# A change to a kernel

A Trainium2 kernel in Tile for eight cores. Each change is traced through the code before it is run; then its result is given, and at the end why.

## The inputs

From the reference program:

~~~python
D_MODEL = 2048
BATCH = 1
SEQ = 512
DEPTH = 1
S5_WIDTH = D_MODEL // 4
S5_GROUP = 16
S5_GROUPS = S5_WIDTH // S5_GROUP
S5_STATE = 64
S5_DT_MIN = 1e-3
S5_DT_MAX = 1e-1
POOL_WIDTH = D_MODEL // 4
POOL_WINDOWS = (2, 4, 8, 16)
POOL_NGROUPS = len(POOL_WINDOWS)
POOL_GROUP = POOL_WIDTH // POOL_NGROUPS
GLA_HEADS = 4
GLA_V_WIDTH = D_MODEL // 2
GLA_K_WIDTH = GLA_V_WIDTH // 2
GLA_DK = GLA_K_WIDTH // GLA_HEADS
GLA_DV = GLA_V_WIDTH // GLA_HEADS
GLA_GATE_RANK = 16
GLA_TAU = 16.0
GLA_CHUNK = 64
MIX_WIDTH = S5_WIDTH + POOL_WIDTH + GLA_V_WIDTH
IN_SPLITS = (S5_WIDTH, POOL_WIDTH, GLA_K_WIDTH, GLA_K_WIDTH, GLA_V_WIDTH, GLA_GATE_RANK, GLA_V_WIDTH)
IN_WIDTH = sum(IN_SPLITS)
D_FF = 5632
CONV_WIDTH = 3
PLE_DIM = 256
EPS = 1e-6
kernel_name = "hymba_s5_pool_gla_hybrid"
~~~

The reference program's inputs, by name, type and shape, before any split over the cores:

~~~text
x: bfloat16 [1, 512, 2048]
p: bfloat16 [1, 1, 512, 256]
norm_mix_w: bfloat16 [1, 2048]
w_in: bfloat16 [1, 2048, 4112]
s5_a_re: bfloat16 [1, 32, 64]
s5_a_im: bfloat16 [1, 32, 64]
s5_log_dt: bfloat16 [1, 32]
s5_b_re: bfloat16 [1, 32, 64, 16]
s5_b_im: bfloat16 [1, 32, 64, 16]
s5_c_re: bfloat16 [1, 32, 16, 64]
s5_c_im: bfloat16 [1, 32, 16, 64]
s5_d: bfloat16 [1, 512]
s5_w_glu: bfloat16 [1, 512, 512]
s5_b_glu: bfloat16 [1, 512]
pool_w: bfloat16 [1, 4, 128, 128]
pool_scale: bfloat16 [1, 512]
gla_w_a2: bfloat16 [1, 16, 512]
gla_b_a: bfloat16 [1, 512]
gla_norm_w: bfloat16 [1, 256]
w_out: bfloat16 [1, 2048, 2048]
norm_ffn_w: bfloat16 [1, 2048]
w_up: bfloat16 [1, 2048, 11264]
conv_w: bfloat16 [1, 3, 5632]
conv_b: bfloat16 [1, 5632]
w_down: bfloat16 [1, 5632, 2048]
norm_ple_w: bfloat16 [1, 2048]
w_ple: bfloat16 [1, 256, 2048]
w_pg: bfloat16 [1, 2048, 2048]
final_norm_w: bfloat16 [2048]
~~~

## The kernel

This version passes the check below. Parts that the changes do not touch are left out, as marked.

~~~python
import math
import ml_dtypes
import numpy as np
import concourse.bass as bass
from concourse import mybir
ALL = ("core_a", "core_b", "hbm")
HEAD = ("core_a", "core_b")
GROUPS = [list(range(8))]
BF = mybir.dt.bfloat16
F32 = mybir.dt.float32
I32 = mybir.dt.int32
U16 = mybir.dt.uint16
# ... lines 13 to 66 left out
    mult = np.concatenate([np.arange(7, -1, -1), np.arange(1, 9), [0.5], 8.0 * np.arange(1, 65)]).astype(np.float32)
# ... lines 68 to 81 left out
def kernel(tc, ins, outs):
    nc = tc.nc
    V, A, P, T = nc.vector, nc.scalar, nc.gpsimd, nc.tensor
# ... lines 85 to 92 left out
    S = nc.sync
    LE, TS = "natural_log_exp_and_others", "silu_and_others"
    with (
        tc.sbuf_pool(name="w", bufs=1) as wp,
        tc.sbuf_pool(name="s", bufs=1) as sp,
        tc.psum_pool(name="ps", bufs=1) as pp,
    ):
        def acc(name, shape=(128, 512), dt=F32):
            return pp.tile(list(shape), dt, name=name, tag="acc", bufs=5)
        def mix(name, shape=(128, 512), dt=F32):
            return pp.tile(list(shape), dt, name=name, tag="mix", bufs=3)
        def tmp(name, shape, dt=F32, bufs=1, tag=None):
# ... lines 105 to 115 stand in the diff
            xtt = [wp.tile([128, 2, D], BF, name=f"xt{h}", tag=f"M{h}") for h in range(2)]
            xt = [xtt[i // 2][:, i % 2, :] for i in range(4)]
            win = wp.tile([128, 16, 656], BF, name="win", tag="R1")
            wsrc = ins["w_in"][0].rearrange("(k p) n -> p k n", p=128)
            head = pid // 2
            def load_win(dst, off, n, pieces):
                st = 16 // pieces
                for i in range(pieces):
                    ks = slice(st * i, st * i + st)
                    s_ = wsrc[:, ks, bass.ds(off, n)] if not isinstance(off, int) else wsrc[:, ks, off:off + n]
                    S.dma_start(out=win[:, ks, dst:dst + n], in_=s_)
            for i in range(2):
                for c in range(2):
                    S.dma_start(out=xt[i][:, 1024 * c:1024 * c + 1024], in_=xin[128 * i:128 * i + 128, 1024 * c:1024 * c + 1024])
# ... lines 130 to 133 left out
            cr = tmp("crep", [64, 512], BF, tag="mmsg", bufs=2)
            cst = wp.tile([128, 896], BF, name="cst")
            for i in range(4):
                ks = slice(4 * i, 4 * i + 4)
                if i == 2:
                    S.dma_start(out=vrc[0:1, :], in_=ins["gla_norm_w"][:, :])
                    S.dma_start(out=vrc[1:2, :], in_=ins["gla_b_a"][:, :])
                    S.dma_start(out=vrc[2:3, 0:64], in_=ins["s5_b_glu"][:, :])
                    S.dma_start(out=vrc[3:4, 0:64], in_=ins["s5_d"][:, :])
                    S.dma_start(out=ce[:], in_=dram_ce[:, 0:960])
                    S.dma_start(out=wa2[:], in_=ins["gla_w_a2"][0])
                    S.dma_start(out=cr[:], in_=dram_ce[:, 960:1472])
                S.dma_start(out=win[:, ks, 384:448], in_=wsrc[:, ks, bass.ds(pid * 64, 64)])
                S.dma_start(out=win[:, ks, 448:512], in_=wsrc[:, ks, bass.ds(512 + pid * 64, 64)])
            load_win(640, 3072, 16, 1)
            load_win(512, 2048 + pid * 128, 128, 4)
            S.dma_start(out=cst[:], in_=dram_cs[:, :])
# ... lines 151 to 153 left out
            S.dma_start(out=xt[2], in_=xin[256:384, :])
            S.dma_start(out=xt[3], in_=xin[384:512, :])
# ... lines 156 to 184 left out
            poolc = wp.tile([128, 20], F32, name="poolc")
            P.dma_start(out=poolc[:], in_=dram_pool[bass.ds(pidp, 1), :, :].rearrange("o p f -> (o p) f"))
            wglu = wp.tile([64, 8, 64], BF, name="wglu")
            P.dma_start(out=wglu[:], in_=ins["s5_w_glu"][0].rearrange("(r p) c -> p r c", p=64))
            def row(r, n, src):
                S.dma_start(out=vrb[r:r + n, 0:src.shape[-1]], in_=src)
# ... lines 191 to 198 left out
            def wload(out, in_):
                ins = S.dma_start(out=out, in_=in_).ins
                if len(queue) >= 3:
                    tc.add_manual_dep(ins, queue[-3].name, mybir.DependencyInfo(mybir.DependencyClass.Sync, mybir.DependencyReason.DATA), reason="load depth")
                queue.append(ins)
            plw = wp.tile([128, 4, 128], BF, name="plw")
            wload(out=plw[:], in_=ins["pool_w"][0].rearrange("g c d -> c g d"))
# ... lines 206 to 219 left out
            for j in range(3):
                wdt = (256, 256, 192)[j]
                v = wup[:, 8192 * j:8192 * j + 32 * wdt].rearrange("p (k n) -> p k n", k=16)
                wupv.append(v)
# ... lines 224 to 236 left out
            def run(*gens):
                live = list(gens)
                while live:
                    for g in list(live):
                        if next(g, "end") == "end":
                            live.remove(g)
            def rsqrt_pool(out, ss, n, inv):
                v = tmp("rq_v", [128, 4])
                V.tensor_scalar(v[:, 0:n], ss, inv, EPS, ALU.mult, ALU.add)
                P.tensor_tensor(out, v[:, 0:n], neghalf.to_broadcast([128, n]), ALU.pow)
            def rsqrt_steps(out, ss, n, inv):
                v = tmp("rn_v", [128, 8])
                V.tensor_scalar(v[:, 0:n], ss, inv, EPS, ALU.mult, ALU.add)
# ... lines 250 to 256 left out
                for it in range(2):
                    a = tmp("rn_a", [128, 8], bufs=2)
# ... lines 259 to 262 left out
                    if it < 1:
                        y2 = tmp("rn_y", [128, 8], bufs=2)
# ... lines 265 to 267 left out
                    V.scalar_tensor_tensor(o, a[:, 0:n], 1.5, y, ALU.add, ALU.mult)
                    yield
                    y = o
            def rsqrt_dve(out, ss, n, inv):
                run(rsqrt_steps(out, ss, n, inv))
# ... lines 273 to 283 left out
            def bcast_mm(name, rs):
                ps = mix(name + "_ps")
                for t in range(2):
                    dg = tmp("bc_dg", [128, 128], bufs=2)
# ... lines 288 to 290 left out
            def bcast_ev(name, ps):
                out = tmp(name, [128, 256], tag={"rshb1": "g_m"}.get(name))
                (V.tensor_copy if name == "rsxb0" else A.copy)(out[:], ps[:, 0:256])
                return out
            def bcast_tokens(name, rs):
                return bcast_ev(name, bcast_mm(name, rs))
            xTT = wp.tile([128, 20, 512], BF, name="xTT", tag="WD")
            xT = [xTT[:, 0:16, 256 * h:256 * h + 256] for h in range(2)]
            xsq = xTT[:, 16:20, :].rearrange("p a b -> p (a b)")
            rsx = [wp.tile([128, 2], F32, name=f"rsx{h}") for h in range(2)]
            ssx = [wp.tile([128, 2], F32, name=f"ssx{h}") for h in range(2)]
            rsxb = {}
            xtp = {}
            def head_of(g, n):
                for _ in range(n):
                    next(g, None)
                    yield
# ... lines 308 to 317 left out
            def xevac_v(h, kg, c):
                n = c.stop - c.start
                V.tensor_tensor(xT[h][:, 4 * kg:4 * kg + 4, c], xtp[h, kg][:, :, c], vA[:, 4 * kg:4 * kg + 4].unsqueeze(2).to_broadcast([128, 4, n]), ALU.mult)
            def xevac_p(h, kg):
                P.tensor_tensor(xT[h][:, 4 * kg:4 * kg + 4, :], xtp[h, kg][:], vA[:, 4 * kg:4 * kg + 4].unsqueeze(2).to_broadcast([128, 4, 256]), ALU.mult)
            def xevac_a(h, kg, ks=range(4)):
                for k in ks:
                    A.activation(xT[h][:, 4 * kg + k, :], xtp[h, kg][:, k, :], AF.Copy, scale=vA[:, 4 * kg + k:4 * kg + k + 1])
# ... lines 326 to 341 left out
            dvid = tmp("dvid", [128, 4, 128], tag="ygg")
# ... lines 343 to 353 left out
            def bc(ap, n):
                return ap.unsqueeze(2).to_broadcast([128, 4, n])
            def red(dst, src, k):
                V.tensor_scalar(k, src, 1.0 / (2 * math.pi), 12582912.0, ALU.mult, ALU.add)
                V.tensor_scalar(k, k, 12582912.0, None, ALU.subtract)
                V.scalar_tensor_tensor(dst, k, -6.28125, src, ALU.mult, ALU.add)
                V.scalar_tensor_tensor(dst, k, -(2 * math.pi - 6.28125), dst, ALU.mult, ALU.add)
                V.tensor_scalar(dst, dst, 3.1415925, -3.1415925, ALU.min, ALU.max)
            def outer(e, dst, a, pa, b, pb, op):
                sh = [128, 4, 8, 16]
                o = 0 if e is V else 2
                u1, u2 = out_t[:, o], out_t[:, o + 1]
                e.tensor_tensor(u1, a.unsqueeze(2).to_broadcast(sh), pa.unsqueeze(3).to_broadcast(sh), ALU.mult)
                e.tensor_tensor(u2, b.unsqueeze(2).to_broadcast(sh), pb.unsqueeze(3).to_broadcast(sh), ALU.mult)
# ... lines 368 to 372 left out
            def rsxb_make(h):
                rsxb[h] = bcast_tokens(f"rsxb{h}", rsx[h])
# ... lines 375 to 382 left out
            def tables_pre():
# ... lines 384 to 386 left out
                V.tensor_tensor(den, den, t1, ALU.add)
# ... lines 388 to 399 left out
            def tables_em():
                e2, em = sm["e2"], sm["em"]
                V.tensor_scalar(e2, em, -1.0, 1.0, ALU.mult, ALU.add)
                V.reciprocal(e2, e2)
                V.scalar_tensor_tensor(em, em, 2.0, e2, ALU.mult, ALU.mult)
                V.tensor_scalar(sm["r1"], em, 1.0, None, ALU.add)
            def tables_f():
# ... lines 407 to 412 left out
                V.tensor_tensor(NN[:, 0], t3, t2, ALU.add)
                V.tensor_tensor(pim, md["rp"], sn[:, :, 0:16], ALU.mult)
                V.tensor_tensor(P1[:], NN, A1.unsqueeze(1).to_broadcast([128, 2, 4]), ALU.mult)
                V.tensor_tensor(P2[:, 1], NN[:, 0], A2n, ALU.mult)
                V.tensor_tensor(pre, md["rp"], cs[:, :, 0:16], ALU.mult)
                V.tensor_tensor(FF2[:], P1[:], P2[:], ALU.add)
                sh = [128, 2, 4, 16]
                V.tensor_tensor(XY[:], ZZ[:], FF2[:, 0].unsqueeze(1).unsqueeze(3).to_broadcast(sh), ALU.mult)
                V.tensor_tensor(ZS[:], ZS[:], FF2[:, 1].unsqueeze(1).unsqueeze(3).to_broadcast(sh), ALU.mult)
                V.tensor_tensor(XY[:], XY[:], ZS[:], ALU.add)
# ... lines 423 to 426 left out
            def hT_part(i, eng):
# ... lines 428 to 431 left out
                (A.copy if eng is A else V.tensor_copy)(hT[:, i, :, :], ps[:])
            def tz_part():
# ... lines 434 to 437 left out
                V.tensor_tensor(tz[:], dvid[:], tps[:], ALU.add)
# ... lines 439 to 442 left out
            zp = wp.tile([128, 16 + 512], F32, name="zp")
# ... lines 444 to 446 left out
            P.memset(zp[64:128, 0:16], 0.0)
            hbg = wp.tile([64, 1], F32, name="hbg")
            mg = [wp.tile([128, 8, 516], U16, name=f"mg{h}", tag=f"M{h}") for h in range(2)]
            hg = [wp.tile([128, 2, 8, 258], U16, name=f"hg{h}", tag=("M2", "M0")[h]) for h in range(2)]
# ... lines 451 to 462 left out
            def win_part(h, nm, k0=0, k1=16):
# ... lines 464 to 469 left out
                    for k in range(k0, k1):
                        for t in range(2):
                            mm(ps[:, t, :], xT[h][:, k, 128 * t:128 * t + 128], win[:, k, 512:656], k == 0 and t == 0, k == 15, **NB)
                elif nm == "kq":
                    ps = acc(f"pkq{h}", [128, 2, 256])
                    for i in (1, 0):
                        for k in range(16):
                            mm(ps[:, i, :], win[:, k, 128 * i:128 * i + 128], xT[h][:, k, :], k == 0, k == 15)
                else:
                    ps = acc(f"pr{h}", [128, 256])
                    for k in range(16):
# ... lines 481 to 486 stand in the diff
                V.tensor_tensor(zp[64:128, 16 + 256 * h:272 + 256 * h], pz["sp", h][64:128, :], rsxb[h][64:128, :], ALU.mult)
                zt["ub", h] = ub
            def evac_vg(h):
                glt = tmp("glt", [128, 2, 16], BF, bufs=2)
                vb = tmp("vb", [128, 2, 128], BF, bufs=2)
                for t in range(2):
                    V.tensor_scalar(glt[:, t, :], pz["vg", h][:, t, 128:144], rsx[h][:, t:t + 1], None, ALU.mult)
                for t in range(2):
                    A.activation(vb[:, t, :], pz["vg", h][:, t, 0:128], AF.Copy, scale=rsx[h][:, t:t + 1])
                zt["glt", h], zt["vb", h] = glt, vb
            def gate(h):
# ... lines 498 to 509 left out
                e_ = tmp("g_e", [128, 256])
                m_ = tmp("g_m", [128, 256])
                A.activation(e_[:], lps[:], AF.Abs, bias=ba)
                V.tensor_scalar(m_[:], lps[:], ba, 0.0, ALU.add, ALU.min)
                yield
                A.activation(e_[:], e_[:], AF.Exp, scale=-1.0)
                A.activation(e_[:], e_[:], AF.Ln, bias=1.0)
                yield
                V.tensor_tensor(m_[:], m_[:], e_[:], ALU.subtract)
                b_ = tmp("g_b", [128, 256])
                V.tensor_tensor_scan(b_[:], reset, m_[:], 0.0, ALU.mult, ALU.add)
# ... lines 521 to 525 left out
                V.tensor_tensor(el[:].rearrange("p (c t) -> p c t", c=4), b4, b4[:, :, 63:64].to_broadcast([128, 4, 64]), ALU.subtract)
                A.activation(en[:], b_[:], AF.Exp, scale=-1.0 / 16)
                A.activation(eb[:], b_[:], AF.Exp, scale=1.0 / 16)
                A.activation(el[:], el[:], AF.Exp, scale=-1.0 / 16)
# ... lines 530 to 532 left out
            def s5(h):
# ... lines 534 to 556 left out
                V.tensor_tensor(g1[:], g1[:], g2[:], ALU.add)
                yield
                for g in range(4):
                    init = 0.0 if h == 0 else vst[:, g, j0 - 1:j0]
                    V.tensor_tensor_scan(vst[:, g, j0:j0 + 32], r8[:, g:g + 1].to_broadcast([128, 32]), g1[:, g, :], init, ALU.mult, ALU.add)
# ... lines 562 to 574 left out
                V.tensor_scalar(sq_[:], sq_[:], 0.044715, 1.0, ALU.mult, ALU.add)
# ... lines 576 to 579 left out
                yield
                A.activation(sq_[:], sq_[:], AF.Ln, bias=1.0)
                A.activation(sq_[:], sq_[:], AF.Exp, scale=-1.0)
                y2 = tmp("y2", [128, 4, 32], BF)
                V.tensor_tensor(y2[:], yps[:], sq_[:], ALU.mult)
                yield
                bps = mix(f"bps{h}", [64, 8, 32])
                for t in range(8):
                    for g in range(4):
                        o = 48 - 16 * g
                        mm(bps[:, t, :], bstrip[:, t, o:o + 64], y2[:, g, :], g == 0, g == 3)
# ... lines 591 to 621 stand in the diff
                kd = tmp("kd", [128, 256], BF)
                kk = tmp("kk", [128, 256], BF)
                ks = tmp("ks", [128, 256])
                V.tensor_tensor(ks[:], pz["kq", h][:, 1, :], rsxb[h][:], ALU.mult)
                V.tensor_tensor(kk[:], ks[:], el[:], ALU.mult)
                V.tensor_tensor(kd[:], ks[:], en[:], ALU.mult)
                zt["k", h] = (kd, kk)
                yield
                kps = mix(f"kps{h}", [128, 2, 128], BF)
                for t in range(2):
                    T.transpose(kps[:, t, :], kk[:, 128 * t:128 * t + 128], ident)
                yield
                kkT = tmp("kkT", [128, 2, 128], BF)
                A.copy(kkT[:], kps[:])
                zt["kT", h] = kkT
                yield
            def gla_q(h):
                qd = tmp("qd", [128, 256], BF)
                qs = tmp("qs", [128, 256])
                V.tensor_tensor(qs[:], pz["kq", h][:, 0, :], rsxb[h][:], ALU.mult)
                V.scalar_tensor_tensor(qd[:], qs[:], 128.0 ** -0.5, zt["e", h][0][:], ALU.mult, ALU.mult)
                zt["gla", h] = (qd, zt["k", h][0], zt["kT", h])
                yield
            def gla_a(h):
                eb, en, el = zt["e", h]
                qd, kd, kkT = zt["gla", h]
                vb = zt["vb", h]
                vps_ = [mix(f"kvp{h}_{e}", [128, 2, 128]) for e in range(2)]
                for c in range(4):
                    t, o = c // 2, 64 * (c % 2)
                    mm(vps_[c % 2][:, t, :], kkT[o:o + 64, t, :], vb[o:o + 64, t, :], True, True)
                sps = mix(f"sps{h}", [128, 2, 128])
                scT = tmp("scT", [128, 2, 128], BF)
                for t in range(2):
                    mm(sps[:, t, :], kd[:, 128 * t:128 * t + 128], qd[:, 128 * t:128 * t + 128], True, True)
                yield
                zt["sb", h] = []
                for c in range(4):
                    if h + c > 0:
                        sb = tmp("sb", [128, 128], BF, bufs=4)
                        A.copy(sb[:], Sstt[:, c % 2, :])
                        zt["sb", h].append((c, sb))
                    if h == 0 or c < 3:
                        V.scalar_tensor_tensor(Sstt[:, 1 - c % 2, :], Sstt[:, c % 2, :], eb[:, 64 * c + 63:64 * c + 64], vps_[c % 2][:, c // 2, :], ALU.mult, ALU.add)
                    if c == 0:
                        V.tensor_tensor(scT[:], sps[:], gmask.unsqueeze(1).to_broadcast([128, 2, 128]), ALU.mult)
                    yield
                zt["scT", h] = scT
            def gla_silu(h):
                A.activation(zt["sr", h][:], zt["sr", h][:], AF.Silu)
            def gla_r(h):
                sr = tmp("sr", [128, 256])
                V.tensor_tensor(sr[:], pz["r", h][:], rsxb[h][:], ALU.mult)
                zt["sr", h] = sr
            def gla_b(h, msg):
                qd, vb, scT = zt["gla", h][0], zt["vb", h], zt["scT", h]
                ops = mix(f"ops{h}", [128, 256])
                for t in range(2):
                    mm(ops[:, 128 * t:128 * t + 128], vb[:, t, :], scT[:, t, :], t == 0, False, **NB)
                for c, sb in zt["sb", h]:
                    mm(ops[:, 64 * c:64 * c + 64], sb[:], qd[:, 64 * c:64 * c + 64], False, c == 3, **NB)
                osq = tmp("osq", [128, 256], BF)
                A.activation(osq[:], ops[:], AF.Square)
                V.scalar_tensor_tensor(msg[:, 0:256], ops[:], vC[:, 0:1], zt["sr", h][:], ALU.mult, ALU.mult)
                yield
                qps = mix(f"qps{h}", [128, 2])
                for t in range(2):
                    mm(qps[:, t:t + 1], osq[:, 128 * t:128 * t + 128], ones_b[:], True, True)
                V.tensor_copy(msg[:, 512:516].bitcast(F32), qps[:])
                yield
            def glu(h, msg, msgr):
                yg, yh = zt["y", h]
                lup = mix(f"lup{h}", [64, 256])
                for r in range(8):
                    mm(lup[:], wglu[:, r, :], yg[:, r, :], r == 0, r == 7)
                yield
                gt = tmp("gt", [64, 256], tag="ks")
                A.activation(gt[:], lup[:], AF.Tanh, bias=hbg[:], scale=0.5)
                yield
                V.scalar_tensor_tensor(msg[0:64, 256:512], gt[:], 1.0, yh[:], ALU.add, ALU.mult)
                allgather(mg[h][:], msgr[:])
                yield
            def pool_scale():
                P.tensor_tensor(wopool[:], wopool[:], vB[:, 35:39].unsqueeze(2).to_broadcast([128, 4, 256]), ALU.mult)
            plT = wp.tile([128, 4, 128], BF, name="plT")
            def pool_t():
                pps = mix("pps", [128, 4, 128], BF)
                for g in range(4):
                    T.transpose(pps[:, g, :], plw[:, g, :], ident)
                A.copy(plT[:], pps[:])
            def pool_w(r2, eng):
                ps = mix(f"wps{r2}", [128, 2, 256])
                for e in range(2):
                    mm(ps[64:128, e, :], plT[:, r2, 64 * e:64 * e + 64], wopool[:, r2, :], True, True)
                (A.copy if eng is A else V.tensor_copy)(wo[64:128, 2 * r2:2 * r2 + 2, 1, :], ps[64:128, :, :])
            hres = wp.tile([128, 4, 256], F32, name="hres")
            def transpose_out(msg, src, e, wcol, pool=None):
# ... lines 719 to 721 left out
                for c in range(2):
                    V.tensor_scalar(msg[:, 128 * c:128 * c + 128], ps[:, c, :], vB[:, wcol + c:wcol + c + 1], None, ALU.mult)
            def sumsq_into(msg, src, e):
                junk = tmp("junk", [128, 256], BF)
                A.activation(junk[:], src, AF.Square, accum_out=msg[:, 256:258].bitcast(F32))
            wst = {}
            def wout_rh(h):
                G = mg[h][:].bitcast(BF)
                ss = tmp("m_ss", [128, 2, 4])
                part = G[:, :, 512:516].bitcast(F32).rearrange("p (g e) t -> p t g e", e=2)
                V.tensor_tensor(ss[:], part[:, :, :, 0], part[:, :, :, 1], ALU.add)
# ... lines 733 to 735 left out
            def wout_mm(h, e):
                G = mg[h][:].bitcast(BF)
                t = 2 * h + e
                tok = lambda c: slice(256 * c + 128 * e, 256 * c + 128 * e + 128)
                pr = mix(f"wor{t}", [128, 256])
                for r in range(8):
                    mm(pr[:], G[:, r, tok(1)], wo[:, r, 1, :], r == 0, r == 7)
                ph = [acc(f"woh{t}_{i}", [128, 2, 256]) for i in range(2)]
                for g in range(4):
                    for r in range(2):
                        mm(ph[g // 2][:, g % 2, :], G[:, 2 * g + r, tok(0)], wo[:, 2 * g + r, 0, :], r == 0, r == 1)
                wst[h, e] = (pr, ph)
            def wout_comb(h, e):
                t = 2 * h + e
                rh = wst[h]
                pr, ph = wst[h, e]
                msgr = tmp("hmsg", [128, 258], U16, bufs=3)
                ht = hres[:, t, :]
                V.tensor_tensor(ht, pr[:], xcol[:, t, :], ALU.add)
                yield
                for g in range(4):
                    V.scalar_tensor_tensor(ht, ph[g // 2][:, g % 2, :], rh[:, e, g:g + 1], ht, ALU.mult, ALU.add)
                    yield
                sumsq_into(msgr[:].bitcast(BF), ht, e)
                wst[h, e] = msgr
            def wout_send(h, e):
                msgr = wst[h, e]
                ht = hres[:, 2 * h + e, :]
                msg = msgr[:].bitcast(BF)
                transpose_out(msg, ht, e, 39)
                allgather(hg[h][:, e, :, :], msgr[:])
            fg0 = wp.tile([128, 3, 8, 512], BF, name="fg0", tag="R1")
            fg = [
# ... lines 769 to 773 left out
            def token_rs(G, name):
                ss = tmp("t_ss", [128, 2])
                V.tensor_reduce(ss[:], G[:, :, :, 256:258].bitcast(F32).rearrange("p e r t -> p e (r t)"), AX.X, ALU.add)
# ... lines 777 to 781 left out
            def up_rs(h):
                rs = token_rs(hg[h][:].bitcast(BF), "rsh")
                rshb[h] = bcast_tokens(f"rshb{h}", rs)
            upps = {}
            def up_mm(h, i):
                G = hg[h][:].bitcast(BF)
                ps = acc(f"up{h}_{i}", [128, 2, 256])
                o = 128 * (i % 2)
                cols = ((o, 256 + o), (o, 256 + o), (0, 256) if i == 4 else (128,))[i // 2]
                for n, c in enumerate(cols):
                    for k in range(16):
                        mm(ps[:, n, :], wupv[i // 2][:, k, c:c + 128], G[:, :, k // 2, 128 * (k % 2):128 * (k % 2) + 128], k == 0, k == 15)
                upps[h, i] = ps
            def up_ev(h, i):
                rb = rshb[h]
                ps = upps[h, i]
                np_ = 128 if i < 5 else 64
                q = slice(0, np_)
                if i < 5:
                    wc = [vB[:, 5 * j + i:5 * j + i + 1] for j in range(4)]
                    val = ps[:, 1, :]
                else:
                    wc = [vB[0:64, 20 + j:21 + j] for j in range(4)]
                    val = ps[64:128, 0, :]
# ... lines 806 to 819 stand in the diff
                o = 256 * (i % 2)
                V.tensor_tensor(fm[q, o:o + 256], val, gc[q, :], ALU.mult)
                if i == 5:
                    V.tensor_copy(fm[64:128, o:o + 256], fm[0:64, o:o + 256])
                if i % 2 == 1:
                    allgather(fg[h][i // 2], fm[:])
            fgt = [wp.tile([128, 4, 256], BF, name=f"fgt{h}", tag=("wopool", "ptok")[h]) for h in range(2)]
            h2g = [wp.tile([128, 2, 8, 258], U16, name=f"h2g{h}", tag=("M1", "M2")[h]) for h in range(2)]
            plps = {}
            pT = wp.tile([128, 2, 512], BF, name="pT")
            def ple_t():
# ... lines 831 to 843 left out
            def fgt_copy(h):
                tail = fg[h][2][:, :, 256:512].rearrange("p (m e) t -> p m e t", e=2)
                A.copy(fgt[h][0:64, :, :], tail[0:64, :, 0, :])
                A.copy(fgt[h][64:128, :, :], tail[64:128, :, 1, :])
            def down_mm(h, e, wd, i0=0, i1=6):
                F = fg[h]
                if i0 == 0:
                    dst[h, e] = acc(f"dn{h}_{e}", [128, 256])
                ps = dst[h, e]
                for i in range(i0, i1):
                    for r in range(8 if i < 5 else 4):
                        o = 256 * (i % 2) + 128 * e
                        lhs = F[i // 2][:, r, o:o + 128] if i < 5 else fgt[h][:, r, 128 * e:128 * e + 128]
                        mm(ps[:], lhs, wd[:, 8 * i + r, :], i == 0 and r == 0, i == 5 and r == 3)
            def down_comb(h, e):
                msgr = tmp("hmsg", [128, 258], U16, bufs=3)
                msg = msgr[:].bitcast(BF)
                ht = hres[:, 2 * h + e, :]
                V.tensor_tensor(ht, dst[h, e][:], ht, ALU.add)
                sumsq_into(msg, ht, e)
                dst[h, e] = msgr
            def down_send(h, e):
# ... lines 866 to 868 left out
                allgather(h2g[h][:, e, :, :], msgr[:])
                V.scalar_tensor_tensor(ht, plps[h][:, e, :], 0.5, ht, ALU.mult, ALU.add)
            pgst = {}
            def pg_mm(h, e, wpg):
                G = h2g[h][:].bitcast(BF)
# ... lines 874 to 878 left out
            def pg_rs(h):
                rs = token_rs(h2g[h][:].bitcast(BF), "rsp")
                V.tensor_scalar(rs[:], rs[:], 0.5, None, ALU.mult)
                pgst[h] = rs
            def pg_chain(h, e):
# ... lines 884 to 886 left out
                A.activation(g_[:], pgst[h, e][:], AF.Tanh, scale=rs[:, e:e + 1])
                V.scalar_tensor_tensor(g_[:], plps[h][:, e, :], 0.5, g_[:], ALU.mult, ALU.mult)
                yield
                V.tensor_tensor(g_[:], g_[:], hres[:, t, :], ALU.add)
                yield
                msgr = tmp("omsg", [128, 258], U16, bufs=2)
                msg = msgr[:].bitcast(BF)
                junk = tmp("junk", [128, 256], BF)
                A.activation(junk[:], g_[:], AF.Square, accum_out=msg[:, 256:258].bitcast(F32))
                V.tensor_tensor(msg[:, 0:256], g_[:], fnw[:], ALU.mult)
                allgather(ogv[:, t, :, :], msgr[:])
                yield
            def pg_tail(h, es=(0, 1)):
                n = len(es)
                og = ogv[:, 2 * h + es[0]:2 * h + es[0] + n, :, :].bitcast(BF)
                ss = tmp("o_ss", [128, 2])
                V.tensor_reduce(ss[:, 0:n], og[:, :, :, 256:258].bitcast(F32).rearrange("p e r t -> p e (r t)"), AX.X, ALU.add)
                ro = tmp("o_rs", [128, 2], bufs=2)
                rsqrt_dve(ro[:, 0:n], ss[:, 0:n], n, 1.0 / D)
                for i, e in enumerate(es):
                    t = 2 * h + e
                    ot = otv[:, e, :, :]
                    A.activation(ot[:, 5:8, :], og[:, i, 5:8, 0:256], AF.Copy, scale=ro[:, i:i + 1])
                    V.tensor_scalar(ot[:, 0:5, :], og[:, i, 0:5, 0:256], ro[:, i:i + 1], None, ALU.mult)
                    S.dma_start(out=outs[0][0][128 * t:128 * t + 128, :], in_=ot.rearrange("p r c -> p (r c)"))
            full = slice(0, 256)
            pre, pim = md["pre"], md["pim"]
            xb, yb = XY[:, 0], XY[:, 1]
            A.preload_act_table_set(LE)
# ... lines 916 to 925 left out
            V.tensor_tensor(md["rp"], mult[:, 0:16].unsqueeze(1).to_broadcast([128, 4, 16]), bc(sm["xre"], 16), ALU.mult)
            square(0, 1)
            A.activation(md["rp"], md["rp"], AF.Exp)
            A.preload_act_table_set(TS)
            A.activation(sm["em"], sm["xre"], AF.Tanh, scale=0.5)
            red(sm["th"], sm["th"], redk4[:])
            V.tensor_tensor(sn[:], mult.unsqueeze(1).to_broadcast([128, 4, NM]), bc(sm["th"], NM), ALU.mult)
# ... lines 933 to 935 left out
            A.activation(cs[:], cs[:], AF.Sin, scale=-1.0, bias=hpi)
            A.preload_act_table_set(LE)
            rv0 = tmp("rq_v", [128, 4])
            V.tensor_scalar(rv0[:, 0:2], ssx[0][:], 1.0 / D, EPS, ALU.mult, ALU.add)
            with tc.high_priority():
                P.tensor_tensor(rsx[0][:], rv0[:, 0:2], neghalf.to_broadcast([128, 2]), ALU.pow)
            tables_pre()
            xevac_v(0, 0, full)
# ... lines 944 to 947 left out
            rsxb_ps = bcast_mm("rsxb0", rsx[0])
            tables_f()
            xevac_a(0, 1)
            xevac_a(0, 2)
            sp_part(0, 4, 12)
            rsxb[0] = bcast_ev("rsxb0", rsxb_ps)
            xevac_a(0, 3)
            outer(V, gext[:, :, 0:8, :], xb, pre[:, :, 0:8], yb, pim[:, :, 0:8], ALU.add)
# ... lines 956 to 967 left out
            outer(P, q1[:], S1[:], pre[:, :, 8:16], S2[:], pim[:, :, 8:16], ALU.add)
            outer(V, gm2[:], xb, pim[:, :, 0:8], yb, pre[:, :, 0:8], ALU.subtract)
            g_s5 = s5(0)
            next(g_s5)
            next(g_s5)
            win_part(0, "vg", 0, 8)
            dps = mix("dps", [128, 4])
            for g in range(4):
                mm(dps[:, g:g + 1], rep[:, g, :], dvb[:], True, True)
            V.tensor_copy(dv[:], dps[:])
            P.tensor_tensor(dvid[:], identf.unsqueeze(1).to_broadcast([128, 4, 128]), dv[:].unsqueeze(2).to_broadcast([128, 4, 128]), ALU.mult)
            outer(P, q2[:], S2[:], pre[:, :, 8:16], S1[:], pim[:, :, 8:16], ALU.subtract)
            hT_part(1, A)
            win_part(0, "vg", 8, 16)
            next(g_s5)
            evac_vg(0)
            square(1, 0)
# ... lines 985 to 990 stand in the diff
            next(g_s5)
            next(g_gate)
            next(g_s5)
            next(g_gate)
            kq_part(0, 0)
            next(g_s5)
            next(g_gate)
            next(g_s5)
# ... lines 999 to 1008 stand in the diff
            xtrans(1, (0, 1), (0, 1))
            late_vec()
# ... lines 1011 to 1023 stand in the diff
            xtrans(1, (2, 3), (0, 1))
            g_rs = rsqrt_steps(rsx[1][:], ssx[1][:], 2, 1.0 / D)
            run(head_of(g_rs, 2))
            xevac_a(1, 0, (0, 1))
            run(head_of(g_a, 2), head_of(g_rs, 4))
            xevac_a(1, 0, (2,))
            run(head_of(g_a, 1), head_of(g_rs, 2))
            xevac_a(1, 0, (3,))
            run(g_a, g_rs)
            sp_part(1, 0, 4)
# ... lines 1034 to 1052 stand in the diff
            run(head_of(g_s5, 2))
            next(g_s5)
            next(g_s5)
            win_part(1, "vg", 8, 16)
            evac_vg(1)
# ... lines 1058 to 1089 stand in the diff
                wload(out=wd[:, 8 * i:8 * i + 8, :], in_=dsrc[:, 128 * i:128 * i + 128, :].rearrange("r p c -> p r c"))
# ... lines 1091 to 1158 stand in the diff
            pg_rs(0)
            run(pg_chain(0, 0))
            down_mm(1, 1, wd)
            down_comb(1, 1)
            pg_mm(0, 1, wpg)
            down_send(1, 1)
            run(pg_chain(0, 1))
            pg_mm(1, 0, wpg)
            pg_rs(1)
            run(pg_chain(1, 0))
            pg_mm(1, 1, wpg)
            run(pg_chain(1, 1))
# ... lines 1171 to 1173 left out
~~~

## The check

Each version is built for the chip and then run in the instruction-level simulator with its race detector on. The run must end, and the outputs must be finite and agree with the reference within bounds. A version can fail by a data race, a semaphore race, a deadlock, NaN or inf, wrong values, a read of memory that it has not written, or a refusal by the build. The simulator fills memory that was never written with NaN and refuses most reads of bytes that still belong to an earlier tile. Tile gives a tile its slot at its first write; tiles of one tag take their slots in the order in which the code first writes them, while other ready work may be reordered; a deadlock over slots is found when the kernel is built.

## Change 1, to the kernel above

~~~diff
--- before.py
+++ after.py
@@ -105,11 +105,25 @@
             return sp.tile(list(shape), dt, name=name, tag=tag or name, bufs=bufs)
         def mm(out, lhsT, rhs, start, stop, **kw):
             return T.matmul(out, lhsT, rhs, start=start, stop=stop, **kw)
-        def allgather(out, in_, n=None):
-            with tc.collective(replica_groups=GROUPS, shared_outs=[out], sems=1) as cc:
-                (recv,) = cc.sems
-                inc = cc.remote_dma_broadcast_einops(out, in_, remote_sem=recv, repeat="R p f -> S p R f")
-                cc.wait_inc(recv, inc, acquire=[out])
+        class Exchange:
+            def __init__(self, outs):
+                self.cm = tc.collective(replica_groups=GROUPS, shared_outs=outs, sems=len(outs))
+                self.cc = self.cm.__enter__()
+                self.sems = list(self.cc.sems)
+            def send(self, out, in_):
+                recv = self.sems.pop(0)
+                inc = self.cc.remote_dma_broadcast_einops(out, in_, remote_sem=recv, repeat="R p f -> S p R f")
+                self.cc.wait_inc(recv, inc, acquire=[out])
+                if not self.sems:
+                    self.cm.__exit__(None, None, None)
+                    current.pop()
+        current = []
+        def exchange(outs):
+            current.append(Exchange(outs))
+        def allgather(out, in_):
+            if not current:
+                exchange([out])
+            current[-1].send(out, in_)
         ENG = mybir.EngineType
         with tc.manual_schedule(engines={ENG.PE, ENG.DVE, ENG.Activation, ENG.SP}):
             xin = ins["x"][0]
@@ -481,6 +495,7 @@
                         mm(ps[:], win[:, k, 256:384], xT[h][:, k, :], k == 0, k == 15)
                 pz[nm, h] = ps
             zt = {}
+            ygs = [None, xTT[0:64, 16:20, :].rearrange("p a b -> p (a b)").rearrange("p (r t) -> p r t", r=8)]
             def evac_sp(h):
                 ub = tmp("ub", [64, 256], BF, bufs=2)
                 V.tensor_tensor(ub[:], pz["sp", h][0:64, :], rsxb[h][0:64, :], ALU.mult)
@@ -591,31 +606,31 @@
                 yield
                 ym = tmp("ym", [64, 256], BF)
                 V.tensor_copy(ym[:].rearrange("p (j t) -> p t j", t=8), bps[:])
-                yg = tmp("yg", [64, 8, 256], BF, tag="ygg")
-                allgather(yg[:], ym[:])
+                yg = ygs[h]
+                allgather(yg, ym[:])
                 yield
                 yh = tmp("yh", [64, 256])
                 V.tensor_scalar(yh[:], ym[:], 0.5, None, ALU.mult)
                 zt["y", h] = (yg, yh)
                 yield
-            def pooling(h, msg):
+            def pooling(h, msg, E):
                 b0 = 16 + 256 * h
                 e0 = b0 + 256
                 q_ = slice(64, 128)
                 w2 = tmp("p_a", [128, 272])
                 w4 = tmp("p_b", [128, 272])
-                V.tensor_tensor(w2[q_, 2:272], zp[q_, b0 - 14:e0], zp[q_, b0 - 15:e0 - 1], ALU.add)
-                yield
-                V.scalar_tensor_tensor(w4[q_, 4:272], w2[q_, 2:270], poolc[q_, 0:1], w2[q_, 4:272], ALU.mult, ALU.add)
-                yield
-                V.scalar_tensor_tensor(w2[q_, 8:272], w4[q_, 4:268], poolc[q_, 1:2], w4[q_, 8:272], ALU.mult, ALU.add)
-                yield
-                V.scalar_tensor_tensor(w4[q_, 16:272], w2[q_, 8:264], poolc[q_, 2:3], w2[q_, 16:272], ALU.mult, ALU.add)
-                yield
-                V.scalar_tensor_tensor(msg[q_, 256:512], w4[q_, 16:272], poolc[q_, 3:4], zp[q_, b0:e0], ALU.mult, ALU.subtract)
+                E.tensor_tensor(w2[q_, 2:272], zp[q_, b0 - 14:e0], zp[q_, b0 - 15:e0 - 1], ALU.add)
+                yield
+                E.scalar_tensor_tensor(w4[q_, 4:272], w2[q_, 2:270], poolc[q_, 0:1], w2[q_, 4:272], ALU.mult, ALU.add)
+                yield
+                E.scalar_tensor_tensor(w2[q_, 8:272], w4[q_, 4:268], poolc[q_, 1:2], w4[q_, 8:272], ALU.mult, ALU.add)
+                yield
+                E.scalar_tensor_tensor(w4[q_, 16:272], w2[q_, 8:264], poolc[q_, 2:3], w2[q_, 16:272], ALU.mult, ALU.add)
+                yield
+                E.scalar_tensor_tensor(msg[q_, 256:512], w4[q_, 16:272], poolc[q_, 3:4], zp[q_, b0:e0], ALU.mult, ALU.subtract)
                 if h == 0:
-                    V.tensor_tensor(w2[q_, 0:16], w4[q_, 16:32], poolc[q_, 4:20], ALU.mult)
-                    V.tensor_tensor(msg[q_, 256:272], w2[q_, 0:16], zp[q_, 16:32], ALU.subtract)
+                    E.tensor_tensor(w2[q_, 0:16], w4[q_, 16:32], poolc[q_, 4:20], ALU.mult)
+                    E.tensor_tensor(msg[q_, 256:272], w2[q_, 0:16], zp[q_, 16:32], ALU.subtract)
                 yield
             def gla_k(h):
                 eb, en, el = zt["e", h]
@@ -806,14 +821,20 @@
                 gt = tmp("u_g", [128, 272], tag=("u_g0", "u_g1")[i % 2])
                 V.tensor_copy(gt[q, 0:2], halo[q, i, :])
                 V.tensor_tensor(gt[q, 2:258], ps[q, 0, :], rb[q, :], ALU.mult)
+                yield
+                gc = tmp("u_c", [128, 256], tag=("u_c0", "u_c1")[i % 2])
+                A.activation(gc[q, :], gt[q, 2:258], AF.Identity, bias=wc[3], scale=wc[2])
+                yield
+                V.scalar_tensor_tensor(gc[q, :], gt[q, 1:257], wc[1], gc[q, :], ALU.mult, ALU.add)
+                yield
+                V.scalar_tensor_tensor(gc[q, :], gt[q, 0:256], wc[0], gc[q, :], ALU.mult, ALU.add)
+                yield
+                A.activation(gc[q, :], gc[q, :], AF.Silu)
                 if h == 0:
                     V.tensor_copy(halo[q, i, :], gt[q, 256:258])
-                gc = tmp("u_c", [128, 256], tag=("u_c0", "u_c1")[i % 2])
-                A.activation(gc[q, :], gt[q, 2:258], AF.Identity, bias=wc[3], scale=wc[2])
-                V.scalar_tensor_tensor(gc[q, :], gt[q, 1:257], wc[1], gc[q, :], ALU.mult, ALU.add)
-                V.scalar_tensor_tensor(gc[q, :], gt[q, 0:256], wc[0], gc[q, :], ALU.mult, ALU.add)
-                A.activation(gc[q, :], gc[q, :], AF.Silu)
+                yield
                 V.tensor_tensor(gc[q, :], gc[q, :], rb[q, :], ALU.mult)
+                yield
                 if i % 2 == 0:
                     fmt[h] = tmp("fm", [128, 512], BF, bufs=2)
                 fm = fmt[h]
@@ -985,6 +1006,12 @@
             g_gate = gate(0)
             run(head_of(g_s5, 2), head_of(g_gate, 2))
             tz_part()
+            ygt = tmp("yg", [64, 8, 256], BF, tag="ygg")
+            ygs[0] = ygt[:]
+            msgr0 = tmp("mmsg", [128, 516], U16, bufs=2)
+            msg0 = msgr0[:].bitcast(BF)
+            run(pooling(0, msg0, P))
+            exchange([ygs[0], mg[0][:], hg[0][:, 0], ygs[1], hg[0][:, 1]])
             V.tensor_scalar(hbg[:], vC[0:64, 2:3], 0.5, None, ALU.mult)
             next(g_gate)
             kq_part(0, 1)
@@ -999,10 +1026,6 @@
             next(g_gate)
             win_part(0, "r")
             next(g_s5)
-            msgr0 = tmp("mmsg", [128, 516], U16, bufs=2)
-            msg0 = msgr0[:].bitcast(BF)
-            g_pool = pooling(0, msg0)
-            run(head_of(g_pool, 2))
             run(g_gate)
             g_k = gla_k(0)
             next(g_k)
@@ -1011,13 +1034,13 @@
             pool_scale()
             square(1, 1)
             next(g_s5)
-            run(head_of(g_k, 2), head_of(g_pool, 2))
+            run(head_of(g_k, 2))
             next(g_s5)
             next(g_s5)
             A.preload_act_table_set(TS)
-            run(gla_q(0), g_pool)
+            run(gla_q(0))
+            run(g_s5)
             gla_r(0)
-            run(g_s5)
             gla_silu(0)
             g_a = gla_a(0)
             next(g_a)
@@ -1034,19 +1057,20 @@
             run(gla_b(0, msg0))
             g_glu = glu(0, msg0, msgr0)
             next(g_glu)
+            xevac_v(1, 1, full)
+            xevac_a(1, 2)
+            next(g_glu)
             rsxb_ps = bcast_mm("rsxb1", rsx[1])
-            pool_t()
-            xevac_v(1, 1, full)
-            next(g_glu)
+            rsxb[1] = bcast_ev("rsxb1", rsxb_ps)
             next(g_glu)
             A.preload_act_table_set(LE)
-            xevac_a(1, 2)
             xevac_v(1, 3, full)
-            rsxb[1] = bcast_ev("rsxb1", rsxb_ps)
+            pool_t()
             pool_w(0, A)
             sp_part(1, 4, 16)
-            pool_w(1, V)
+            pool_w(1, A)
             evac_sp(1)
+            pool_w(2, V)
             g_s5 = s5(1)
             run(head_of(g_s5, 1))
             win_part(1, "vg", 0, 8)
@@ -1058,32 +1082,53 @@
             next(g_s5)
             g_gate = gate(1)
             run(head_of(g_gate, 1))
-            pool_w(2, A)
-            next(g_s5)
-            pool_w(3, V)
+            pool_w(3, A)
+            next(g_s5)
             next(g_gate)
             next(g_gate)
+            next(g_s5)
             wout_mm(0, 0)
+            next(g_gate)
+            next(g_s5)
+            next(g_gate)
+            next(g_s5)
             g_rh = wout_rh(0)
-            run(head_of(g_rh, 7))
-            run(head_of(g_s5, 1), head_of(g_gate, 1), g_rh)
-            g_c = wout_comb(0, 0)
-            next(g_c)
-            run(head_of(g_s5, 2), g_c)
+            run(g_rh, head_of(g_gate, 1))
             kq_part(1, 1)
             wout_mm(0, 1)
-            next(g_s5)
+            g_c = wout_comb(0, 0)
+            run(g_c, head_of(g_s5, 1))
             wout_send(0, 0)
             next(g_gate)
             g_c = wout_comb(0, 1)
             run(head_of(g_c, 2))
             next(g_s5)
-            run(g_c, head_of(g_s5, 1))
-            next(g_gate)
+            next(g_s5)
+            run(g_c)
             kq_part(1, 0)
             wout_send(0, 1)
             run(g_s5, g_gate)
             win_part(1, "r", 0, 16)
+            msgr1 = tmp("mmsg", [128, 516], U16, bufs=2)
+            msg1 = msgr1[:].bitcast(BF)
+            run(pooling(1, msg1, P))
+            exchange([mg[1][:], fg[0][0], hg[1][:, 0], hg[1][:, 1], fg[0][1], fg[0][2]])
+            g_k = gla_k(1)
+            run(g_k)
+            A.preload_act_table_set(TS)
+            run(gla_q(1))
+            gla_r(1)
+            gla_silu(1)
+            g_a = gla_a(1)
+            next(g_a)
+            up_mm(0, 0)
+            run(g_a)
+            up_rs(0)
+            run(gla_b(1, msg1))
+            g_glu = glu(1, msg1, msgr1)
+            next(g_glu)
+            next(g_glu)
+            next(g_glu)
             wd = wp.tile([128, 44, 256], BF, name="wd", tag="WD")
             dsrc = ins["w_down"][0].rearrange("(r x) c -> r x c", r=8)
             for i in range(5):
@@ -1091,68 +1136,51 @@
             dtail = dsrc[:, 640:704, :].rearrange("(m e) q c -> e q m c", e=2)
             for e in range(2):
                 wload(out=wd[64 * e:64 * e + 64, 40:44, :], in_=dtail[e])
-            msgr1 = tmp("mmsg", [128, 516], U16, bufs=2)
-            msg1 = msgr1[:].bitcast(BF)
-            g_k = gla_k(1)
-            run(head_of(g_k, 2), head_of(pooling(1, msg1), 6))
-            run(g_k)
-            A.preload_act_table_set(TS)
-            run(gla_q(1))
-            gla_r(1)
-            gla_silu(1)
-            up_mm(0, 0)
-            up_rs(0)
-            run(gla_a(1))
-            run(gla_b(1, msg1))
-            g_glu = glu(1, msg1, msgr1)
-            next(g_glu)
-            next(g_glu)
-            next(g_glu)
-            up_ev(0, 0)
+            run(up_ev(0, 0))
             up_mm(0, 1)
-            up_ev(0, 1)
+            run(up_ev(0, 1))
+            wout_mm(1, 0)
             up_mm(0, 2)
-            up_ev(0, 2)
-            wout_mm(1, 0)
             run(wout_rh(1))
-            run(wout_comb(1, 0))
+            g_e = up_ev(0, 2)
+            run(wout_comb(1, 0), g_e)
+            wout_mm(1, 1)
+            wout_send(1, 0)
             up_mm(0, 3)
-            wout_send(1, 0)
-            wout_mm(1, 1)
-            up_ev(0, 3)
-            run(wout_comb(1, 1))
-            up_mm(0, 4)
+            g_e = up_ev(0, 3)
+            run(wout_comb(1, 1), head_of(g_e, 2))
             wout_send(1, 1)
-            up_ev(0, 4)
-            up_mm(0, 5)
-            up_ev(0, 5)
+            run(g_e)
+            for i in range(4, 6):
+                up_mm(0, i)
+                run(up_ev(0, i))
             wpg = wp.tile([128, 16, 256], BF, name="wpg", tag="WO")
             for c in range(4):
                 wload(out=wpg[:, 4 * c:4 * c + 4, :], in_=ins["w_pg"][0][512 * c:512 * c + 512, :].rearrange("(k p) c -> p k c", p=128))
             up_mm(1, 0)
             up_rs(1)
-            up_ev(1, 0)
+            run(up_ev(1, 0))
             for i in range(1, 6):
                 up_mm(1, i)
                 if i == 3:
                     ple_t()
-                up_ev(1, i)
+                run(up_ev(1, i))
             fgt_copy(0)
             down_mm(0, 0, wd)
             ple_mm(0)
             down_comb(0, 0)
-            down_mm(0, 1, wd, 0, 2)
+            down_mm(0, 1, wd)
+            fin = wp.tile([128, 12352], U16, name="fin", tag="R1")
+            ogv = fin[:, 0:8256].rearrange("p (t r c) -> p t r c", t=4, r=8)
+            otv = fin[:, 8256:12352].bitcast(BF).rearrange("p (t r c) -> p t r c", t=2, r=8)
+            exchange([h2g[0][:, 0], h2g[0][:, 1], h2g[1][:, 0], ogv[:, 0], h2g[1][:, 1], ogv[:, 1], ogv[:, 2], ogv[:, 3]])
             down_send(0, 0)
-            down_mm(0, 1, wd, 2, 6)
             fgt_copy(1)
             ple_mm(1)
             down_comb(0, 1)
             down_mm(1, 0, wd, 0, 2)
             down_send(0, 1)
             down_mm(1, 0, wd, 2, 6)
-            fin = wp.tile([128, 12352], U16, name="fin", tag="R1")
-            ogv = fin[:, 0:8256].rearrange("p (t r c) -> p t r c", t=4, r=8)
-            otv = fin[:, 8256:12352].bitcast(BF).rearrange("p (t r c) -> p t r c", t=2, r=8)
             down_comb(1, 0)
             pg_mm(0, 0, wpg)
             down_send(1, 0)
~~~

### Trace

1. The diff in order.
 - `allgather` becomes a class `Exchange`: one collective opened for several outputs with `sems=len(outs)`, closed at the last send; a stack `current` holds it.
 - `ygs`: yg of half 1 moves to `xTT[0:64,16:20,:]` (tag WD); half 0 keeps tag `ygg`.
 - `s5` sends into `ygs[h]`.
 - `pooling` takes an engine `E`; both calls pass GpSimd.
 - `up_ev` becomes a generator; the halo copy moves after Silu.
 - Exchange 1 is opened after `tz_part()`; `msgr0` and pooling(0) move up.
 - `rsxb1`, `pool_t`, `pool_w`, `xevac` and `gla_r(0)` are reordered.
 - `wout_mm(0,0)` moves against s5(1) and gate(1).
 - Exchange 2 opens after `win_part(1,"r")`; the `wd` loads move after glu(1).
 - The up/wout order for half 1 changes; exchange 3 and `fin` open after `down_mm(0,1)`.

2. Do the sends match the lists? Exchange 1 holds 5 semaphores: yg0, mg0, hg0[0], yg1, hg0[1]. Senders: s5(0), glu(0), `wout_send(0,0)`, s5(1), `wout_send(0,1)`. s5(1) receives 1+2+1+1+1+1+1+1+1+1 = 11 nexts before `wout_send(0,0)`, then 2 before `wout_send(0,1)`. The number of yields in s5 is left out. It does not decide the pairing: `send` takes `out` explicitly and pops a semaphore in code order, which is the same on all eight cores, so a swap changes only which semaphore serves which buffer. The last two s5 yields follow the send. An early or late send still falls inside exchange 1 provided five sends occur before `exchange(` number 2; `run(g_s5, g_gate)` finishes s5(1) before it. That closes.

3. Exchange 2 has 6: glu(1) sends mg1; up_ev(0,1) sends fg0[0]; two wout_send; `run(g_e)` after the second finishes up_ev(0,3), fg0[1]; up_ev(0,5) sends fg0[2]. Six pops, then the stack is empty and up_ev(1,i) opens single collectives. Exchange 3 has 8: down_send(0,0), (0,1), (1,0), pg_chain(0,0), down_send(1,1), pg_chain(0,1), (1,0), (1,1). Eight pops in exactly the listed order.

4. Is each shared buffer free when announced? mg0 (M0) follows xt[0], xt[1]; the later squares and transposes are of half 1, in M1. `ygt` (tag `ygg`) follows `dvid`, whose reader `V.tensor_tensor(tz[:], dvid[:], tps[:], ALU.add)` stands one line earlier in `tz_part()`. hg0 uses M2, whose former owner is in left-out lines; the printed lines show no use of it afterwards. In exchange 2, hg1 (M0) follows mg0, read last by `wout_mm(0,1)`; fg0 (R1) follows `win`, read last by `win_part(1,"r",0,16)` just above. In exchange 3, h2g0 (M1) follows mg1, h2g1 (M2) follows hg0, read by `up_mm(0,*)`, and `fin` (R1) follows fg0, read last by the now complete `down_mm(0,1,wd)`. All are older in code.

5. yg1 aliases `xsq`, which is `xTT[:,16:20,:]`. `square(1,1)` runs after exchange 1 is announced, and `square` presumably uses xsq as scratch; its body is left out. Could a peer's half-1 ym land under it? A peer sends ym(1) only after its s5(1), which on its in-order Vector queue stands behind glu(0): `V.scalar_tensor_tensor(msg[0:64, 256:512], gt[:]...)`. That needs `lup`, which reads yg0 from all cores, this one included. This core's yg0 send comes from s5(0), whose nexts run 2+1+2+5 = 10 before `square(1,1)`, then 11, 12, 13. The tail still needs Ln/Exp on ScalarE, y2, bps and ym. If square runs on ScalarE or VectorE, strict FIFO (the Trainium skill, PSUM page) places it before those steps, provided the send is not already past at next 10. The segment count is left out; the preload of TS after next 13 puts the Ln/Exp of s5 shortly before it, which fits a send at 12 or 13. No printed line breaks the chain.

6. Who reads yg1, and does `wd` overwrite it? `mm(lup[:], wglu[:, r, :], yg[:, r, :]...)` in glu(1) precedes the `wd` lines now, and `wd` shares tag WD, so its first write waits for that reader. Shape: 4×512 = 2048 = 8×256 on 64 partitions, the old tile's shape.

7. GpSimd pooling: operands are `zp`, `w2`, `w4`, `poolc`, msg, all SBUF, so the rule that GpSimd cannot touch PSUM holds. Partitions 64–127 are used throughout, so each Q7 core reads only its own partitions between steps. `scalar_tensor_tensor` on GpSimd: the Trainium skill does not say whether that engine takes it; `tensor_tensor` is already used there. First write: `w2[2:272]` is written before `w2[2:270]` is read; `w4[4:272]` before `w4[4:268]`; `w2[8:272]` before `w2[8:264]`. zp for h=0 reads columns 1..271: 0:16 from the memset, 16:272 from evac_sp(0), which s5(0) also needs and which therefore lies earlier. For h=1 it reads 257..527, all written by then. msg rows 64–127 come from GpSimd and 0–63 from glu, both before the glu send.

8. `up_ev` as generator: each call is inside `run` or a `g_e` finished by `run`. The old halo was read into `gt[0:2]` before its new write, and `gt[256:258]` is unchanged until then. Slots u_g0/u_g1 and u_c0/u_c1 alternate. fm is created at even i and filled at odd i.

9. PSUM. acc (5): woh0 a,b, pkq1, woh1 a,b are five live; `pr1` then reuses one freed by wout_comb(0,*), ahead of it. mix (3): wor0 stays until `wout_comb(0,0)`; between are two s5 steps, gate steps, then wor1. If wor1 has to take wor0's slot, its matmul waits for a Vector read that itself does not need wor1. The s5 and gate allocations are partly left out, and gate's lps is consumed in early steps. For half 1, wor2, wor3 and two transposes rotate after comb(1,0) has read wor2.

10. Table sets: Tanh of glu(0) runs before `preload(LE)`; Copy between is in every set. `run(g_s5)` before `gla_r(0)` leaves only yh on Vector. rsxb1 is written by `bcast_ev` before `evac_sp(1)` reads it.

11. Forecast: counts, slots and first writes come out consistent. The riskiest new access is yg1 over xsq with `square(1,1)` still to come; the chain through the yg0 gather orders it. GpSimd legality of the fused op and the unseen mix tiles remain. A pass is the likeliest result.

Verdict before the run: it passes the check (chance of passing: 64 in 100).

### Result

The version was refused by the build.

~~~text
ValueError: I-627: Engine Pool is invalid for TensorScalarPtr instruction. Must be DVE. A scalar_tensor_tensor runs only on the Vector engine (DVE), and the compiler refuses the program. Use nc.vector.scalar_tensor_tensor
~~~

## Trying a fix

I-627 names the engine Pool and a `scalar_tensor_tensor`, which the build takes only on DVE. The change replaced `V` by the parameter `E` in `pooling`, and both `run(pooling(0, msg0, P))` and `run(pooling(1, msg1, P))` pass `P`. Four lines of the body are `E.scalar_tensor_tensor`, so every call asks Pool for the fused form; step 7 raised this as a doubt and left it open. A repair must keep the arithmetic on GpSimd, as the change intends, or go back to Vector. The kernel already gives `P.tensor_tensor` with a `to_broadcast` column, so each fused line can be a product and a sum. The last product needs an fp32 place: `w2[q_, 16:272]` is dead there, while `msg` is bf16 and `w4[q_, 16:32]` is read again. No other printed `P` or `E` line uses the fused form.

~~~diff
--- before.py
+++ after.py
@@ -622,11 +622,15 @@
                 E.tensor_tensor(w2[q_, 2:272], zp[q_, b0 - 14:e0], zp[q_, b0 - 15:e0 - 1], ALU.add)
                 yield
-                E.scalar_tensor_tensor(w4[q_, 4:272], w2[q_, 2:270], poolc[q_, 0:1], w2[q_, 4:272], ALU.mult, ALU.add)
-                yield
-                E.scalar_tensor_tensor(w2[q_, 8:272], w4[q_, 4:268], poolc[q_, 1:2], w4[q_, 8:272], ALU.mult, ALU.add)
-                yield
-                E.scalar_tensor_tensor(w4[q_, 16:272], w2[q_, 8:264], poolc[q_, 2:3], w2[q_, 16:272], ALU.mult, ALU.add)
-                yield
-                E.scalar_tensor_tensor(msg[q_, 256:512], w4[q_, 16:272], poolc[q_, 3:4], zp[q_, b0:e0], ALU.mult, ALU.subtract)
+                E.tensor_tensor(w4[q_, 4:272], w2[q_, 2:270], poolc[q_, 0:1].to_broadcast([64, 268]), ALU.mult)
+                E.tensor_tensor(w4[q_, 4:272], w4[q_, 4:272], w2[q_, 4:272], ALU.add)
+                yield
+                E.tensor_tensor(w2[q_, 8:272], w4[q_, 4:268], poolc[q_, 1:2].to_broadcast([64, 264]), ALU.mult)
+                E.tensor_tensor(w2[q_, 8:272], w2[q_, 8:272], w4[q_, 8:272], ALU.add)
+                yield
+                E.tensor_tensor(w4[q_, 16:272], w2[q_, 8:264], poolc[q_, 2:3].to_broadcast([64, 256]), ALU.mult)
+                E.tensor_tensor(w4[q_, 16:272], w4[q_, 16:272], w2[q_, 16:272], ALU.add)
+                yield
+                E.tensor_tensor(w2[q_, 16:272], w4[q_, 16:272], poolc[q_, 3:4].to_broadcast([64, 256]), ALU.mult)
+                E.tensor_tensor(msg[q_, 256:512], w2[q_, 16:272], zp[q_, b0:e0], ALU.subtract)
                 if h == 0:
                     E.tensor_tensor(w2[q_, 0:16], w4[q_, 16:32], poolc[q_, 4:20], ALU.mult)
~~~

Pool now receives only `tensor_tensor`, a form the passing kernel already runs there. The widths 268, 264, 256 and 256 match their operands, the products stay fp32, every column read has been written, and no tile is added. What remains is what the refusal hid: the early announcement of `ygs[1]` over `xsq` before `square(1,1)`, the longer exchanges, and PSUM slots in left-out lines. That weighs against an otherwise sound patch. Chance of passing: 66 in 100.

The patched version passed the check.

The run confirms that the refusal is gone and that the exchanges and the early announcement of `ygs[1]` pass the check; the patched version was not run on a chip. The patch cures the fault. Pooling stays on GpSimd and no ordering is added. It gives up the fused form: eight `tensor_tensor` instructions per call stand where four fused ones stood. No other printed place needs mending.

## Why change 1 failed

The deciding rule comes from the build's message: `scalar_tensor_tensor` is an operation of the Vector engine alone, wherever its operands lie. Before the change `pooling` wrote these steps as `V.scalar_tensor_tensor`, which kept them legal. The refusal falls on the operation and not on its access patterns or on timing.

On a chip. The build refuses this version, so no program exists and nothing reaches a chip.

The trace in hindsight. Step 7 went wrong. It reached the right operation, left its legality on GpSimd undecided beside the remark that "`tensor_tensor` is already used there", and passed on to first writes. Step 11 named the question as still open and yet wrote "A pass is the likeliest result".

The printed code held a sign: the visible Pool arithmetic, in `rsqrt_pool`, `xevac_p`, `pool_scale`, the `rsx[0]` and `dvid` lines and `outer(P, ...)`, is `tensor_tensor` in every case, while each printed `scalar_tensor_tensor` before the change is called on `V`. That split does not prove the rule, but it marked eight new instructions of a kind without a printed precedent on that engine.

Step 7's check that all operands are in SBUF was right and settled only the PSUM rule. Its split of the `msg` rows between GpSimd and `glu` holds only for columns 256 to 511: `gla_b` writes `msg[:, 0:256]` and `msg[:, 512:516]` on all 128 rows from Vector, also before the send, so the slip decides nothing. The lists and counts of steps 2 and 3 and the PSUM tiles of step 9 stand unchanged in the patched version, which passed.

To carry over. When a change moves vector arithmetic to GpSimd, check every operation by name for that engine: `tensor_tensor` being accepted there says nothing for `scalar_tensor_tensor`, which the build admits only on the Vector engine.
